# A change to a kernel

A Trainium2 kernel in Tile. Each change is traced through the code before it is run; then its result is given, and at the end why.

## The inputs

From the reference program:

~~~python
D_MODEL = 1024
BATCH = 1
SEQ = 256
DEPTH = 2
N_EVEN = (DEPTH + 1) // 2
N_ODD = DEPTH // 2
D_FF = 2816
N_MOD = 9
EPS = 1e-6
ATT_HEADS = 4
ATT_QK_DIM = 64
ATT_V_DIM = 2 * ATT_QK_DIM
QK_COLS = ATT_HEADS * 2 * ATT_QK_DIM
ATT_WIDTH = ATT_HEADS * ATT_V_DIM
Q_BLOCK = 128
POOL_WINDOWS = (2, 4, 8, 16)
POOL_GROUPS = len(POOL_WINDOWS)
POOL_WIDTH = D_MODEL // 2
POOL_GROUP_DIM = POOL_WIDTH // POOL_GROUPS
AB_IN_WIDTH = 2 * QK_COLS + ATT_WIDTH + POOL_WIDTH
MIX_WIDTH = ATT_WIDTH + POOL_WIDTH
CONV_WIDTH = D_MODEL
CONV_K = 3
DEPTH_2 = 1
ROPE_THETA = 500000.0
NORM_EPS = 1e-6
MLA_HEADS = 8
MLA_NOPE = 64
MLA_ROPE = 32
MLA_V = 64
KV_LORA = 4 * MLA_V
Q_LORA = 3 * KV_LORA
ATTN_Q_BLOCK = 128
MOBA_HEADS = 8
MOBA_HD = 64
MOBA_ROT = MOBA_HD // 4
MOBA_BLOCK = 256
MOBA_TOPK = 3
MOBA_Q_CHUNK = 32
N_GROUPS = 4
EXPERTS_PER_GROUP = 8
N_EXPERTS = N_GROUPS * EXPERTS_PER_GROUP
EXPERT_TOPK = 2
EXPERT_FF = 256
EXPERT_BLOCK = 256
IN_WIDTH = sum(IN_SPLITS)
def setup_inputs(seed=0):
    out = dict(first_inputs(seed))
    for name, value in second_inputs(seed + 1).items():
        if name != "x":
            out[name + "_2"] = value
    return out
def setup_inputs(seed=0):
    import zlib
    import numpy as np
    out = dict(_drawn_inputs(seed))
    spreads = {}
    factors = {'qk_norm_g': 3.026,
     'lambda_q1': 8.0,
     'attn_norm_2': 8.0,
     'q_norm_2': 8.0,
     'kv_norm_2': 8.0,
     'ffn_norm_2': 4.344,
     'b_router_group_2': 7.728,
     'b_router_expert_2': 8.0,
     'final_norm_2': 2.805}
    for name, (base, spread) in spreads.items():
        noise = np.random.default_rng([zlib.crc32(name.encode()), seed]).standard_normal(out[name].shape)
        drawn = base * np.exp(spread * noise) if base else spread * noise
        out[name] = jnp.asarray(drawn.astype(out[name].dtype))
    for name, factor in factors.items():
        out[name] = (out[name] * factor).astype(out[name].dtype)
    return out
~~~

## The kernel

This version passes the check below. Parts that the changes do not touch are left out, as marked.

~~~python
from contextlib import ExitStack
import concourse.bass as bass
import concourse.tile as tile
from concourse import mybir
F32 = mybir.dt.float32
F32R = mybir.dt.float32r
BF16 = mybir.dt.bfloat16
I32 = mybir.dt.int32
AF = mybir.ActivationFunctionType
ALU = mybir.AluOpType
AX = mybir.AxisListType
PSUM = bass.MemoryType.PSUM
P = 128
D = 1024
T = 256
NF = 11
EPS = 1e-6
NRAW = 3
NW = 2
NM8 = 4
CAP = 32
NEG = -1.0e30
BIG = 64.0
VEC = {}
_o = 0
for _n, _w in (("c", 8), ("norm_g", 48), ("b_ada", 144), ("gq", 1), ("gk", 1), ("subln", 1),
               ("pool_scale", 4), ("conv_w", 24), ("attn_norm", 8), ("q_norm", 6), ("kv_norm", 2),
               ("ffn_norm", 8), ("lam", 4), ("br", 36)):
    VEC[_n] = (_o, _w)
    _o += _w
NVEC = _o
CST = {}
_o = 0
for _n, _w in (("ident", 128), ("mask", 128), ("utri", 128), ("iota", 32), ("corr", 64), ("blk", 2)):
    CST[_n] = (_o, _w)
    _o += _w
NCST = _o
class K:
    def __init__(self, tc, A, out, dbg=None):
        self.tc, self.nc, self.A, self.out, self.dbg = tc, tc.nc, A, out, dbg or {}
        self.last_dma = None
    def debug(self, name, t):
        if name in self.dbg:
            self.nc.sync.dma_start(self.dbg[name], t)
    def build(self):
        with ExitStack() as ctx:
            tc = self.tc
            e = ctx.enter_context
            self.cp = e(tc.tile_pool(name="cp", bufs=1))
            self.raw = e(tc.tile_pool(name="raw", bufs=NRAW))
            self.wp = e(tc.tile_pool(name="wp", bufs=NW))
            self.rp = e(tc.tile_pool(name="rp", bufs=1))
            self.m8p = e(tc.tile_pool(name="m8p", bufs=NM8))
            self.tp = e(tc.tile_pool(name="tp", bufs=8))
            self.sp = e(tc.tile_pool(name="sp", bufs=3))
            self.pacc = e(tc.tile_pool(name="pacc", bufs=4, space=PSUM))
            self.pgu = e(tc.tile_pool(name="pgu", bufs=3, space=PSUM))
            self.pmi = e(tc.tile_pool(name="pmi", bufs=1, space=PSUM))
            self.body()
    def t1(self, dt=F32):
        return self.tp.tile([P, T], dt, tag="t1", name="t1", bufs=8)
    def t2(self, dt=F32):
        return self.tp.tile([P, 2 * T], dt, tag="t2", name="t2", bufs=4)
    def pp(self):
        return self.tp.tile([P, 768], F32, tag="pp", name="pp", bufs=2)
    def m8(self, dt=F32):
        t = self.m8p.tile([P, 8, T], dt, tag="m8", name="m8")
        return t[:, 0:4, :], t[:, 4:8, :]
    def gap_begin(self, a, b):
        nc = self.nc
        aH = self.rp.tile([P, 8, T + 2], F32R, tag="xaH", name="xaH")
        aL = self.rp.tile([P, 8, T + 2], F32R, tag="xaL", name="xaL")
        nc.scalar.copy(aH[:, :, T:T + 1], b.unsqueeze(2))
        nc.vector.tensor_tensor(aH[:, :, T + 1:T + 2], b.unsqueeze(2), aH[:, :, T:T + 1].bitcast(F32), op=ALU.subtract)
        return {"a": a, "b": b, "aH": aH, "aL": aL}
    def gap_chunk(self, n, k):
        nc = self.nc
        g = n["a"][:, k:k + 1]
        nc.scalar.activation(n["aH"][:, k, :T], self.xT[:, k, :], AF.Copy, scale=g)
        nc.vector.scalar_tensor_tensor(n["aL"][:, k, :T], self.xT[:, k, :], g, n["aH"][:, k, :T].bitcast(F32),
                                       op0=ALU.mult, op1=ALU.subtract)
    def gap_end(self, n, stat):
        ps = self.rstd_rows(stat)
        rb = self.tp.tile([P, T], F32, tag="rb", name="rb", bufs=1)
        self.nc.scalar.copy(rb, ps[:, :T])
        n["rb"] = rb
        n["h"] = self.h_tiles()
        for k in range(8):
            self.h_chunk(k, n["h"], rb, n["a"], n["b"], k >= 2)
    def pair(self, src0, src1, xH, xL, n, ready=None):
        w = [self.split(src0, 8, T), self.split(src1, 8, T)]
        pss = [self.gu(), self.acc(), self.gu(), self.acc()]
        mm = self.nc.tensor.matmul
        for k in range(8):
            if ready is not None and k % 2 == 0:
                ready(k // 2)
            for i in range(4):
                wh, wl = w[i // 2]
                c = slice((i % 2) * P, (i % 2) * P + P)
                mm(pss[i][:, :n], wh[:, k, c], xH[:, k, :n], start=(k == 0), stop=False, skip_group_check=True)
                mm(pss[i][:, :T], wh[:, k, c], xL[:, k, :T], start=False, stop=False, skip_group_check=True)
                mm(pss[i][:, :n], wl[:, k, c], xH[:, k, :n], start=False, stop=(k == 7), skip_group_check=True)
        return pss
    def gap_fin(self, n, ps):
        nc = self.nc
        col = self.small(1, tag="gc")
        nc.vector.tensor_reduce(col, ps[:, T:T + 2], AX.X, ALU.add)
        t = self.t1()
        nc.vector.tensor_tensor(t, ps[:, :T], n["rb"], op=ALU.mult)
        return t, col
    def a4(self, dt=F32):
        return self.tp.tile([P, 4, T], dt, tag="a4", name="a4", bufs=2)
    def small(self, w, dt=F32, tag="s"):
        return self.sp.tile([P, w], dt, tag=f"{tag}{w}", name=f"sm{w}")
    def acc(self):
        return self.pacc.tile([P, 512], F32, tag="acc", name="acc")
    def gu(self):
        return self.pgu.tile([P, 512], F32, tag="gu", name="gu")
    def mi(self):
        return self.pmi.tile([P, 512], F32, tag="mi", name="mi")
    def set_ring(self, raw, wsp):
        self.ring, self.ri, self.wring, self.wi = raw, 0, wsp, 0
    def slot(self):
        kind = self.ring[self.ri % len(self.ring)]
        self.ri += 1
        if kind == "m8":
            return self.m8p.tile([P, 2048], F32, tag="m8", name="raw")
        return self.raw.tile([P, 2048], F32, tag="raw", name="raw")
    def load(self, src, n=2048):
        r = self.slot()
        self.dma(r[:, :n], src)
        return r
    def dma(self, dst, src):
        d = self.nc.sync.dma_start(dst, src)
        if self.last_dma is not None:
            self.tc.add_manual_dep(d.ins, self.last_dma.name, mybir.DependencyInfo(
                mybir.DependencyClass.NoSync, mybir.DependencyReason.DATA), reason="loads in order")
        self.last_dma = d.ins
    def split(self, src, nk, n):
        r = self.load(src, nk * n)
        if self.wring[self.wi % len(self.wring)] == "mix":
            wh = self.rp.tile([P, 2048], F32R, tag="mixH", name="wh")
            wl = self.rp.tile([P, 2048], F32R, tag="mixL", name="wl")
        else:
            wh = self.wp.tile([P, 2048], F32R, tag="wh", name="wh")
            wl = self.wp.tile([P, 2048], F32R, tag="wl", name="wl")
        self.wi += 1
        w = nk * n
        self.nc.scalar.copy(wh[:, :w], r[:, :w])
        self.nc.vector.tensor_tensor(wl[:, :w], r[:, :w], wh[:, :w].bitcast(F32), op=ALU.subtract)
        v = lambda t: t[:, :w].rearrange("p (k n) -> p k n", k=nk)
        return v(wh), v(wl)
    def mm3(self, out, wh, wl, xh, xl, start, stop):
        mm = self.nc.tensor.matmul
        mm(out, wh, xh, start=start, stop=False, skip_group_check=True)
        mm(out, wh, xl, start=False, stop=False, skip_group_check=True)
        mm(out, wl, xh, start=False, stop=stop, skip_group_check=True)
    def v(self, name, i=0, n=None):
        o, w = VEC[name]
        return self.vec[:, o + i:o + i + (w - i if n is None else n)]
    def k(self, name, i=0, n=None):
        o, w = CST[name]
        return self.cst[:, o + i:o + i + (w - i if n is None else n)]
    def mod_col(self, l, i):
        return self.sp.tile([P, 8], F32, tag=f"mod{i}", name="col", bufs=2)
    def bias(self, l, i):
        o = VEC["b_ada"][0] + (l * 9 + i) * 8
        return self.vec[:, o:o + 8]
    def rows_to_col(self, ps, l, i):
        nc = self.nc
        ev = self.t1()
        nc.vector.tensor_copy(ev, ps[:, :T])
        pt = self.gu()
        for h in range(2):
            nc.tensor.transpose(pt[:, h * P:h * P + P], ev[:, h * P:h * P + P], self.ident)
        col = self.mod_col(l, i)
        src = pt[:, :T].rearrange("p (h j z) -> p h j z", h=2, j=4)[:, :, :, 0]
        nc.vector.tensor_tensor(col.rearrange("p (j h) -> p h j", h=2), src, self.bias(l, i).rearrange("p (j h) -> p h j", h=2), op=ALU.add)
        return col
    def gemv_mm(self, l, i, ps):
        nc = self.nc
        for t in range(4):
            g = self.load(self.A["w_ada"][l * 9 + i - 2, t]).rearrange("p (k n) -> p k n", k=2)
            for kk in range(2):
                k = 2 * t + kk
                for j in range(4):
                    nc.tensor.matmul(ps[32 * j:32 * j + 32, :T], self.cpad[:, k, :], g[:, kk, T * j:T * j + T],
                                     start=(k == 0), stop=(k == 7), skip_group_check=True,
                                     tile_position=(0, 32 * j))
            yield
    def gemv_pieces(self, l, i, res):
        ps = self.gu()
        yield from self.gemv_mm(l, i, ps)
        res[(l, i)] = self.rows_to_col(ps, l, i)
    def gemv_steps(self, l, i, res):
        nc = self.nc
        acc = self.tp.tile([P, 1088], F32, tag="u", name="gacc", bufs=2)[:, :D]
# ... lines 198 to 213 left out
    def first_cols(self, i, q, col):
        nc = self.nc
        g = self.load(self.A["w_ada0"][i, q]).rearrange("p (k n) -> p k n", k=8)
        ps = self.acc()
# ... lines 218 to 222 left out
        ev = self.t1()
        nc.vector.tensor_copy(ev, ps[:, :T])
        pt = self.acc()
        for h in range(2):
            nc.tensor.transpose(pt[:, h * P:h * P + P], ev[:, h * P:h * P + P], self.ident)
        o = col[:, 2 * q:2 * q + 2]
        s2 = self.small(2, tag="fc")
        nc.vector.tensor_reduce(s2, pt[:, :T].rearrange("p (h j z) -> p h j z", h=2, j=4)[:, :, :, 0], AX.X, ALU.add)
        nc.vector.tensor_tensor(o, s2, self.bias(0, i)[:, 2 * q:2 * q + 2], op=ALU.add)
    def scale_col(self, l, n, col):
        a = self.sp.tile([P, 8], F32, tag="acol", name="acol", bufs=4)
        self.nc.vector.scalar_tensor_tensor(a, col, 1.0, self.v("norm_g", (l * 3 + n) * 8, 8), op0=ALU.add, op1=ALU.mult)
        return a
    def sq_add(self, src, stat, fold=False, last=False):
        nc = self.nc
        s = self.tp.tile([P, 512], F32, tag="sq", name="sq", bufs=3)
        nc.scalar.activation(s, src, AF.Square)
        if stat and not last:
            nc.gpsimd.tensor_tensor(stat[0][0], stat[0][0], s, op=ALU.add)
        else:
            stat.append([s, 2])
        if fold:
            t = stat[0][0]
            nc.gpsimd.tensor_tensor(t[:, :T], t[:, :T], t[:, T:], op=ALU.add)
            stat[0][1] = 1
    def col_sum(self, stat):
        st = self.mi()
        pieces = [(s, h) for s, hs in stat for h in range(hs)]
        for n, (s, h) in enumerate(pieces):
            for tt in range(2):
                self.nc.tensor.matmul(st[:, tt:tt + 1], s[:, h * T + tt * P:h * T + tt * P + P], self.ones[:, :1],
                                      start=(n == 0 and tt == 0), stop=(n == len(pieces) - 1), skip_group_check=True)
        return st
    def rsqrt(self, st, n, w=2):
        nc = self.nc
        ms = self.small(w)
        nc.vector.tensor_scalar(ms, st, 1.0 / n, EPS, op0=ALU.mult, op1=ALU.add)
        r = self.small(w, tag="r")
        nc.gpsimd.tensor_tensor(r, ms, self.mhalf[:, :w], op=ALU.pow)
        return r
    def bcast(self, rcol, ps=None):
        ps = self.mi() if ps is None else ps
        for tt in range(2):
            self.nc.tensor.transpose(ps[:, tt * P:tt * P + P], rcol[:, tt:tt + 1].to_broadcast([P, P]), self.ident)
        return ps
    def h_tiles(self):
        return (self.rp.tile([P, 8, T], F32R, tag="hH", name="hH"), self.rp.tile([P, 8, T], F32R, tag="hL", name="hL"))
    def rstd_rows(self, stat):
        return self.bcast(self.rsqrt(self.col_sum(stat)[:, :2], D))
    def h_chunk(self, k, h, rb, a, b, pool=False):
        nc = self.nc
        hH, hL = h
        t, f = self.t1(), self.t1()
        (nc.gpsimd if pool else nc.vector).tensor_tensor(t, self.xT[:, k, :], rb[:, :T], op=ALU.mult)
        if k % 2 == 0:
            nc.scalar.activation(hH[:, k, :], t, AF.Identity, bias=b[:, k:k + 1], scale=a[:, k:k + 1])
            nc.vector.tensor_scalar(f, t, a[:, k:k + 1], b[:, k:k + 1], op0=ALU.mult, op1=ALU.add)
        else:
            nc.scalar.activation(f, t, AF.Identity, bias=b[:, k:k + 1], scale=a[:, k:k + 1])
            nc.scalar.copy(hH[:, k, :], f)
        nc.vector.tensor_tensor(hL[:, k, :], f, hH[:, k, :].bitcast(F32), op=ALU.subtract)
    def split_act(self, src, oH, oL):
        nc = self.nc
        nc.scalar.copy(oH, src)
        nc.vector.tensor_tensor(oL, src, oH.bitcast(F32), op=ALU.subtract)
    def add_res(self, d, srcs, g, stat, nxt=None):
        nc = self.nc
        for j in range(2):
            x = self.xT[:, 2 * d + j, :]
            if g is None:
                nc.vector.tensor_tensor(x, srcs[j], x, op=ALU.add)
            else:
                nc.vector.scalar_tensor_tensor(x, srcs[j], g[:, 2 * d + j:2 * d + j + 1], x, op0=ALU.mult, op1=ALU.add)
        self.sq_add(self.xT[:, 2 * d:2 * d + 2, :].rearrange("p a b -> p (a b)"), stat, d == 2, d == 3)
        if nxt is not None:
            for j in range(2):
                self.gap_chunk(nxt, 2 * d + j)
    def ffn(self, l, j, n, steps, count, ready=None):
        nc = self.nc
        hH, hL = n["h"]
        accs = []
        prev = None
        per = [4 * count * (i + 1) // 8 - 4 * count * i // 8 for i in range(8)]
        def down(prev, p, last):
            aH, aL = prev
            wh, wl = self.split(self.A["ffn_wd"][l, j, p], 2, D)
            if p == 0:
                accs.extend(self.acc() for _ in range(4))
            order = ([(f, d) for f in range(2) for d in range(8)] if not last
                     else [(f, d) for d in range(8) for f in range(2)])
            for f, d in order:
                self.mm3(accs[d // 2][:, (d % 2) * T:(d % 2) * T + T], wh[:, f, d * P:d * P + P], wl[:, f, d * P:d * P + P],
                         aH[:, f, :], aL[:, f, :], start=(p == 0 and f == 0 and d % 2 == 0), stop=(last and f == 1))
        for p in range(NF):
            a4 = self.a4(F32R)
            aH, aL = a4[:, 0:2, :], a4[:, 2:4, :]
            if p == 0:
                g, u = self.A["ffn_wg"][l, j, 0], self.A["ffn_wu"][l, j, 0]
                pss = self.pair(g, u, hH, hL, T, ready) if ready else self.pair(g, u, n["aH"], n["aL"], T + 2)
            else:
                gh, gl = self.split(self.A["ffn_wg"][l, j, p], 8, T)
                uh, ul = self.split(self.A["ffn_wu"][l, j, p], 8, T)
            for f in range(2):
                s, a = self.t1(), self.t1()
                if p > 0:
                    ps = self.gu()
                    c = slice(f * P, f * P + P)
                    for z, (wh, wl) in enumerate(((gh, gl), (uh, ul))):
                        for k in range(8):
                            self.mm3(ps[:, z * T:z * T + T], wh[:, k, c], wl[:, k, c], hH[:, k, :], hL[:, k, :],
                                     start=(k == 0 and z == 0), stop=(k == 7))
                    pg, pu = ps[:, :T], ps[:, T:]
                elif ready:
                    pg, pu = pss[f][:, :T], pss[2 + f][:, :T]
                if p == 0 and not ready:
                    tg, cg = self.gap_fin(n, pss[f])
                    nc.scalar.activation(s, tg, AF.Silu, bias=cg[:, 0:1])
                    tu, cu = self.gap_fin(n, pss[2 + f])
                    nc.vector.scalar_tensor_tensor(a, tu, cu[:, 0:1], s, op0=ALU.add, op1=ALU.mult)
                else:
                    nc.scalar.activation(s, pg, AF.Silu)
                    nc.vector.tensor_tensor(a, s, pu, op=ALU.mult)
                self.split_act(a, aH[:, f, :], aL[:, f, :])
            if prev is not None:
                down(prev, p - 1, False)
            prev = (aH, aL)
            if p >= 2:
                for _ in range(per[min(p - 2, len(per) - 1)]):
                    next(steps, None)
        for _ in steps:
            pass
        down(prev, NF - 1, True)
        return accs
    def ffn_res(self, accs, g, nxt):
        hg = self.sp.tile([P, 8], F32, tag="hg", name="hg", bufs=2)
        self.nc.vector.tensor_scalar(hg, g, 0.5, None, op0=ALU.mult)
        stat = []
        for d in range(4):
            self.add_res(d, (accs[d][:, :T], accs[d][:, T:]), hg, stat, nxt)
        return stat
    def proj_pieces(self, src, nk, cols, xH, xL, evac):
        wh, wl = self.split(src, nk, cols)
        ps = self.gu()
        for f in range(cols // P):
            for k in range(nk):
                self.mm3(ps[:, f * T:f * T + T], wh[:, k, f * P:f * P + P], wl[:, k, f * P:f * P + P],
                         xH[:, k, :], xL[:, k, :], start=(k == 0 and f == 0), stop=(k == nk - 1))
            if f == cols // P - 1:
                evac(ps)
            yield
    def proj(self, src, nk, cols, xH, xL):
        got = []
        for _ in self.proj_pieces(src, nk, cols, xH, xL, got.append):
            pass
        return got[0]
    def tok_pieces(self, src, nk, cols, xH, xL, evac):
        wh, wl = self.split(src, nk, cols)
        ps = self.gu()
        for tt in range(2):
            c = slice(tt * P, tt * P + P)
            for k in range(nk):
                self.mm3(ps[:, tt * cols:tt * cols + cols], xH[:, k, c], xL[:, k, c], wh[:, k, :], wl[:, k, :],
                         start=(k == 0 and tt == 0), stop=(k == nk - 1))
            if tt == 1:
                evac(ps)
            yield
    def proj_tok(self, src, nk, cols, xH, xL):
        got = []
        for _ in self.tok_pieces(src, nk, cols, xH, xL, got.append):
            pass
        return got[0]
    def outproj(self, name, nk, xH, xL, g, order=None, nxt=None):
        order = list(range(nk)) if order is None else order
        stat = []
        for d in range(4):
            wh, wl = self.split(self.A[name][d], nk, T)
            pss = []
            for f in range(2):
                ps = self.acc()
                for i, k in enumerate(order):
                    self.mm3(ps[:, :T], wh[:, k, f * P:f * P + P], wl[:, k, f * P:f * P + P],
                             xH[:, k, :], xL[:, k, :], start=(i == 0), stop=(i == nk - 1))
                pss.append(ps[:, :T])
            self.add_res(d, pss, g, stat, nxt)
        return stat
    def mixer0(self, n, filler, steps, res):
        nc, A = self.nc, self.A
        hH, hL = n["h"]
        (qg, kr), (vt, sq0), (sq1, dT), (oS, osq) = self.m8(), self.m8(), self.m8(), self.m8()
        sq = (sq0, sq1)
        st = self.mi()
        gqk = self.small(1)
        nc.vector.tensor_tensor(gqk, self.v("gq"), self.v("gk"), op=ALU.mult)
        pss = self.pair(A["w_in_ab"][0], A["w_in_ab"][1], n["aH"], n["aL"], T + 2)
        for i in range(4):
            t, c = self.gap_fin(n, pss[i])
            nc.vector.tensor_scalar(qg[:, i, :], t, c[:, 0:1], gqk[:, 0:1], op0=ALU.add, op1=ALU.mult)
            nc.scalar.activation(sq0[:, i, :], t, AF.Square, bias=c[:, 0:1])
        next(steps, None)
        for i in range(2):
            ps = self.proj(A["w_in_ab"][2 + i], 8, T, hH, hL)
            self.wring, self.wi = ["w"], 0
            nc.vector.tensor_copy(kr[:, 2 * i:2 * i + 2, :].rearrange("p a b -> p (a b)"), ps)
            nc.scalar.activation(sq1[:, 2 * i:2 * i + 2, :].rearrange("p a b -> p (a b)"), ps, AF.Square)
            next(steps, None)
        rs = []
        for qk in range(2):
            for tt in range(2):
                for hd in range(4):
                    o = qk * 16 + tt * 8 + hd * 2
                    nc.tensor.matmul(st[:, o:o + 2], sq[qk][:, hd, tt * P:tt * P + P], self.k("blk"),
                                     start=True, stop=True, skip_group_check=True)
            rs.append(self.rsqrt(st[:, qk * 16:qk * 16 + 16], 64, 16))
        for _ in steps:
            pass
        def v_evac(i):
            def f(ps):
                nc.scalar.copy(vt.rearrange("p (t a) b -> p t (a b)", t=2)[:, :, i * T:i * T + T],
                               ps.rearrange("p (t b) -> p t b", t=2))
            return f
# ... lines 443 to 455 left out
        for tt in range(2):
# ... lines 457 to 463 left out
        uT = self.tp.tile([P, 4, 272], F32, tag="u", name="uT", bufs=2)
        nc.gpsimd.memset(uT[:, :, 0:16], 0.0)
        mixH = self.rp.tile([P, 8, T], F32R, tag="mixH", name="mixH")
        mixL = self.rp.tile([P, 8, T], F32R, tag="mixL", name="mixL")
# ... lines 468 to 470 left out
        def u_evac(i):
            def f(ps):
                nc.scalar.copy(uT[:, 2 * i:2 * i + 2, 16:], ps.rearrange("p (a b) -> p a b", a=2))
            return f
        def pool(g):
            cur = uT[:, g, :]
            for i in range(g + 1):
                s = 1 << i
                nx = self.t2()[:, :272]
                nc.gpsimd.memset(nx[:, 0:16], 0.0)
                nc.vector.tensor_tensor(nx[:, 16:], cur[:, 16:], cur[:, 16 - s:272 - s], op=ALU.add)
                cur = nx
            nc.vector.tensor_tensor(cur[:, 16:32], cur[:, 16:32], self.k("corr", g * 16, 16), op=ALU.mult)
            nc.vector.scalar_tensor_tensor(dT[:, g, :], cur[:, 16:], 1.0 / (2 << g), uT[:, g, 16:], op0=ALU.mult, op1=ALU.subtract)
        def pool_mm(g):
            ps = self.gu()
            nc.tensor.matmul(ps[:, :T], pw[:, g * P:g * P + P], dT[:, g, :], start=True, stop=True)
            sc = self.v("pool_scale", g, 1)
            nc.scalar.activation(mixH[:, 4 + g, :], ps[:, :T], AF.Copy, scale=sc)
            nc.vector.scalar_tensor_tensor(mixL[:, 4 + g, :], ps[:, :T], sc, mixH[:, 4 + g, :].bitcast(F32),
                                           op0=ALU.mult, op1=ALU.subtract)
        def pools():
            for g in range(4):
                pool(g)
                pool_mm(g)
            yield
# ... lines 497 to 557 left out
        def chain(*gs):
            for g in gs:
                yield from g
# ... lines 561 to 568 left out
    def pipeline(heads, fill):
        live, todo = [], list(heads)
        while live or todo:
            if todo:
                live.append(todo.pop(0))
            live = [h for h in live if next(h, "end") != "end"]
            next(fill, None)
    def mixer1(self, n, steps):
        nc, A = self.nc, self.A
        hH, hL = n["h"]
        o = VEC["conv_w"][0]
        for d in range(4):
            cs = self.t2()
            if d == 0:
                pss = self.pair(A["w_in_c"][4], A["w_in_c"][8], n["aH"], n["aL"], T + 2)
            else:
                pc = self.proj(A["w_in_c"][4 + d], 8, T, hH, hL)
                nc.scalar.copy(cs, pc)
                next(steps, None)
                px = self.proj(A["w_in_c"][8 + d], 8, T, hH, hL)
            next(steps, None)
            vp = self.pp()[:, :516].rearrange("p (a b) -> p a b", a=2)
            nc.gpsimd.memset(vp[:, :, 0:2], 0.0)
            if d == 0:
                for a in range(2):
                    tc_, cc = self.gap_fin(n, pss[a])
                    tx, cx = self.gap_fin(n, pss[2 + a])
                    nc.scalar.activation(cs[:, a * T:a * T + T], tc_, AF.Identity, bias=cc[:, 0:1])
                    nc.vector.scalar_tensor_tensor(vp[:, a, 2:], tx, cx[:, 0:1], cs[:, a * T:a * T + T], op0=ALU.add, op1=ALU.mult)
            else:
                nc.vector.tensor_tensor(vp[:, :, 2:], cs.rearrange("p (a b) -> p a b", a=2), px.rearrange("p (a b) -> p a b", a=2), op=ALU.mult)
            ys = []
            for a in range(2):
                k = 2 * d + a
                w = [self.vec[:, o + j * 8 + k:o + j * 8 + k + 1] for j in range(3)]
                y = self.t1()
                nc.scalar.activation(y, vp[:, a, 0:T], AF.Copy, scale=w[0])
                nc.vector.scalar_tensor_tensor(y, vp[:, a, 1:T + 1], w[1], y, op0=ALU.mult, op1=ALU.add)
                nc.vector.scalar_tensor_tensor(y, vp[:, a, 2:T + 2], w[2], y, op0=ALU.mult, op1=ALU.add)
                ys.append(y)
            pb = self.proj(A["w_in_c"][d], 8, T, hH, hL)
            if d == 0:
                self.wring, self.wi = ["w"], 0
                mixH = self.rp.tile([P, 8, T], F32R, tag="mixH", name="mixH")
                mixL = self.rp.tile([P, 8, T], F32R, tag="mixL", name="mixL")
            for a in range(2):
                nc.vector.tensor_tensor(ys[a], ys[a], pb[:, a * T:a * T + T], op=ALU.mult)
                self.split_act(ys[a], mixH[:, 2 * d + a, :], mixL[:, 2 * d + a, :])
            next(steps, None)
        for _ in steps:
            pass
        return mixH, mixL
# ... lines 621 to 624 left out
        for tt in range(2):
# ... lines 626 to 630 left out
        for tt in range(2):
# ... lines 632 to 640 left out
        for tt in range(2):
# ... lines 642 to 644 left out
        ri = self.small(2, tag="ri")
        nc.vector.reciprocal(ri, sm)
        for tt in range(2):
# ... lines 648 to 667 left out
    def block2(self, stat):
        nc, A = self.nc, self.A
        hH, hL = self.h_tiles()
# ... lines 671 to 675 left out
        rope = self.raw.tile([P, 2048], F32, tag="raw", name="rope")
# ... lines 677 to 681 left out
        rb = self.tp.tile([P, T], F32, tag="rb", name="rb", bufs=1)
# ... lines 683 to 685 left out
        cqH = self.rp.tile([P, 8, T], F32R, tag="mixH", name="cqH")
        cqL = self.rp.tile([P, 8, T], F32R, tag="mixL", name="cqL")
        def comp(i, norm, H, L, sq):
            ps = self.proj(A["w_in"][i], 8, T, hH, hL)
            for a in range(2):
                g = self.v(norm[0], norm[1] + a, 1)
                nc.scalar.activation(H[:, a, :], ps[:, a * T:a * T + T], AF.Copy, scale=g)
                nc.vector.scalar_tensor_tensor(L[:, a, :], ps[:, a * T:a * T + T], g, H[:, a, :].bitcast(F32), op0=ALU.mult, op1=ALU.subtract)
            self.sq_add(ps, sq)
        def comb(sq, n):
            st = self.col_sum(sq)
            ms = self.small(2)
            r2 = self.small(2, tag="r2")
            nc.vector.tensor_tensor(r2, rcol, rcol, op=ALU.mult)
            nc.vector.scalar_tensor_tensor(ms, st[:, :2], 1.0 / n, r2, op0=ALU.mult, op1=ALU.mult)
            nc.vector.tensor_scalar(ms, ms, EPS, None, op0=ALU.add)
            r = self.small(2, tag="r")
            nc.gpsimd.tensor_tensor(r, ms, self.mhalf[:, :2], op=ALU.pow)
            c = self.sp.tile([P, 2], F32, tag=f"comb{n}", name="comb", bufs=1)
            nc.vector.tensor_tensor(c, r, rcol, op=ALU.mult)
            return c
# ... lines 707 to 709 left out
        def moba(i):
            dst = qb if i < 2 else kb
            ps = self.proj(A["w_in"][4 + i], 8, T, hH, hL)
            x = self.t2()
            nc.scalar.copy(x, ps)
            for a in range(2):
                xa = x[:, a * T:a * T + T]
                s = self.t1()
                nc.vector.stream_shuffle(s, xa, m8)
                nc.vector.tensor_tensor(xa, xa, rt[:, 2, :], op=ALU.mult)
                nc.vector.tensor_tensor(s, s, rt[:, 3, :], op=ALU.mult)
                nc.vector.tensor_tensor(dst[:, 2 * (i % 2) + a, :], xa, s, op=ALU.add)
        sq = []
# ... lines 723 to 732 left out
        ps = self.gu()
# ... lines 734 to 741 left out
        krope = self.tp.tile([P, T], F32, tag="krope", name="krope", bufs=1)
# ... lines 743 to 748 left out
        rk = self.tp.tile([P, T], F32, tag="rk", name="rk", bufs=1)
# ... lines 750 to 754 left out
            def f(ps):
                if i < 2:
                    for a in range(2):
                        for z in range(2):
                            nc.scalar.copy(Q[i][0:64, 2 * a + z, :], ps[64 * z:64 * z + 64, a * T:a * T + T])
                    return
                for a in range(2):
                    x = self.t1()
                    nc.scalar.copy(x, ps[:, a * T:a * T + T])
                    s = self.t1()
                    nc.vector.stream_shuffle(s, x, m16)
                    nc.vector.tensor_tensor(x, x, rt[:, 0, :], op=ALU.mult)
                    nc.vector.tensor_tensor(s, s, rt[:, 1, :], op=ALU.mult)
                    for j in range(4):
                        nc.vector.tensor_tensor(Q[a][64:96, j, :], x[32 * j:32 * j + 32], s[32 * j:32 * j + 32], op=ALU.add)
# ... lines 770 to 793 left out
        def gate_evac(z, i, j):
            def f(pg):
                if i == 0 and j == 0:
                    gt.extend(self.m8())
                nc.vector.tensor_tensor(gt[2 * z + i][:, 2 * j:2 * j + 2, :], pg.rearrange("p (a b) -> p a b", a=2),
                                        rb.unsqueeze(1).to_broadcast([P, 2, T]), op=ALU.mult)
            return f
        def chain():
            for i in range(3):
                yield from self.proj_pieces(A["w_uq"][i], 6, T, cqH, cqL, q_evac(i))
            yield from kv()
            for z in range(2):
                for i in range(2):
                    for j in range(2):
                        yield from self.proj_pieces(A["w_in"][10 + 4 * z + 2 * i + j], 8, T, hH, hL, gate_evac(z, i, j))
        ox = [self.rp.tile([P, 8, T + 2], F32R, tag=t, name="o") for t in ("xaH", "xaL")]
# ... lines 810 to 824 left out
        mH = self.rp.tile([P, 8, T], F32R, tag="mixH", name="mH")
        mL = self.rp.tile([P, 8, T], F32R, tag="mixL", name="mL")
# ... lines 827 to 847 left out
    def first_index(self, val, mx, n, shape, iota):
        nc = self.nc
        eq = self.sp.tile([P] + shape, F32, tag=f"eq{n}", name="eq", bufs=2)
        nc.vector.tensor_tensor(eq, val, mx.to_broadcast([P] + shape), op=ALU.is_equal)
        c = self.sp.tile([P] + shape, F32, tag=f"cd{n}", name="cd", bufs=2)
        nc.vector.scalar_tensor_tensor(c, eq, -BIG, iota, op0=ALU.mult, op1=ALU.add)
        ix = self.sp.tile([P, 2, 1], F32, tag="ix", name="ix", bufs=2)
        nc.vector.tensor_reduce(ix, c, AX.X, ALU.min)
        oh = self.sp.tile([P] + shape, F32, tag=f"oh{n}", name="oh", bufs=2)
        nc.vector.tensor_tensor(oh, c, ix.to_broadcast([P] + shape), op=ALU.is_equal)
        return oh
    def moe(self, stat):
        nc, tc, A = self.nc, self.tc, self.A
        wr = self.tp.tile([P, 8, 36], F32, tag="wr", name="wr", bufs=1)
        nc.sync.dma_start(wr.rearrange("p a b -> p (a b)"), A["w_router"])
        fbY = self.m8p.tile([P, 2048], F32, tag="m8", name="fbY")
# ... lines 864 to 869 left out
        def fetch(upto):
            while state["n"] < min(upto, len(order)):
# ... lines 872 to 876 left out
                if kind == "raw":
                    t = self.raw.tile([P, 2048], F32, tag="raw", name="ex")
                elif kind == "m8":
                    t = self.m8p.tile([P, 2048], F32, tag="m8", name="ex")
                elif kind in ("wh", "wl"):
                    t = self.wp.tile([P, 2048], F32, tag=kind, name="ex")
                else:
                    t = self.rp.tile([P, 2048], F32, tag=kind, name="ex")
                self.dma(t, src)
                self.exq[(g, i)] = t
                state["n"] += 1
        fetch(len(kinds))
        o = VEC["ffn_norm"][0]
        xtok = self.rp.tile([P, 2, D], F32, tag="mixH", name="xtok")
        xres = self.rp.tile([P, 2, D], F32, tag="mixL", name="xres")
        lg = self.mi()
        for k in range(8):
            y = self.t1()
            nc.scalar.activation(y, self.xT[:, k, :], AF.Copy, scale=self.vec[:, o + k:o + k + 1])
            for tt in range(2):
                nc.tensor.matmul(lg[:, tt * 36:tt * 36 + 36], y[:, tt * P:tt * P + P], wr[:, k, :],
                                 start=(k == 0 and tt == 0), stop=(k == 7), skip_group_check=True)
        lgs = self.sp.tile([P, 72], F32, tag="lgs", name="lgs", bufs=1)
        nc.vector.tensor_copy(lgs, lg[:, :72])
        rcol = self.rsqrt(self.col_sum(stat)[:, :2], D)
        L = self.sp.tile([P, 2, 36], F32, tag="L", name="L", bufs=1)
        for tt in range(2):
# ... lines 904 to 912 left out
        G, E = L[:, :, 0:4], L[:, :, 4:36]
        st = lambda w, tag, b=1: self.sp.tile([P, 2, w], F32, tag=tag, name=tag, bufs=b)
# ... lines 915 to 923 left out
        em = self.sp.tile([P, 2, 8, 4], F32, tag="em", name="em", bufs=1)
        for tt in range(2):
# ... lines 926 to 953 left out
        SEL, W = st(32, "SEL"), st(32, "W")
        for tt in range(2):
# ... lines 956 to 959 left out
        selb = self.sp.tile([P, 2, 32], BF16, tag="selb", name="selb", bufs=1)
# ... lines 961 to 980 left out
        accs = [self.acc() for _ in range(4)]
        def prep(g):
            R = self.t2()
# ... lines 984 to 987 left out
            SR = R[:, T:]
            SW = self.t1()
# ... lines 990 to 1048 left out
        for tt in range(2):
# ... lines 1050 to 1062 left out
    def overflow(self, mxi, rank, W, rcol, xres):
        nc, tc, A = self.nc, self.tc, self.A
        n = nc.values_load(mxi[0:1, 0:1], min_val=0, max_val=T, skip_runtime_bounds_check_because="a count of tokens")
        with tc.If(n > CAP):
            wov = self.sp.tile([P, 2, 32], F32, tag="wov", name="wov", bufs=1)
# ... lines 1068 to 1074 left out
            for ex in range(32):
# ... lines 1076 to 1078 left out
                for z, nm in enumerate(("w_exp_gate", "w_exp_up")):
                    w = self.rp.tile([P, 8, T], F32, tag="hL", name="ow")
# ... lines 1081 to 1090 left out
                w = self.rp.tile([P, 8, T], F32, tag="hL", name="ow").rearrange("p a b -> p (a b)")
# ... lines 1092 to 1102 left out
    def body(self):
        nc, A = self.nc, self.A
        self.vec = self.cp.tile([P, NVEC], F32, name="vec")
        self.cst = self.cp.tile([P, NCST], F32, name="cst")
        nc.sync.dma_start(self.vec, A["vecs"])
        nc.sync.dma_start(self.cst, A["cst"])
        self.xT = self.cp.tile([P, 8, T], F32, name="xT")
        nc.sync.dma_start(self.xT.rearrange("p a b -> p (a b)"), A["x"])
        self.ident = self.k("ident")
        self.ones = self.cp.tile([P, P], F32, name="ones")
        nc.vector.memset(self.ones, 1.0)
        self.mhalf = self.cp.tile([P, 32], F32, name="mhalf")
        nc.vector.memset(self.mhalf, -0.5)
        bt = self.cp.tile([P, 4, P], BF16, name="bt")
# ... lines 1117 to 1119 left out
        self.cpad = self.cp.tile([P, 8, 32], F32, name="cpad")
        nc.vector.memset(self.cpad, 0.0)
        nc.scalar.activation(self.cpad[:, :, 0], self.v("c"), AF.Silu)
        ffn_ring = (["raw"] * NRAW + ["m8"] * NM8, ["w", "w", "mix"])
        self.set_ring(*ffn_ring)
        stat = []
# ... lines 1126 to 1128 left out
        a0 = self.sp.tile([P, 8], F32, tag="acol", name="acol", bufs=4)
        rb = self.rstd_rows(stat)
        h = self.h_tiles()
        def ready(q):
            for i in (1, 0):
                self.first_cols(i, q, m[(0, i)])
            c = slice(2 * q, 2 * q + 2)
            nc.vector.scalar_tensor_tensor(a0[:, c], m[(0, 1)][:, c], 1.0, self.v("norm_g", 2 * q, 2), op0=ALU.add, op1=ALU.mult)
            for k in (2 * q, 2 * q + 1):
                self.h_chunk(k, h, rb, a0, m[(0, 0)])
        def steps(*ids):
            for i in ids:
                yield from self.gemv_steps(*i, m)
        plan = [[(0, 2), (0, 3), (0, 4), (0, 5)], [], [(0, 8), (1, 0), (1, 1), (1, 2)],
                [(1, 3), (1, 4), (1, 5), (1, 6)], [], [(1, 8)]]
        begin = lambda l, i: self.gap_begin(self.scale_col(l, i, m[(l, 3 * i + 1)]), m[(l, 3 * i)])
        n = {"h": h}
        for l in range(2):
            accs = self.ffn(l, 0, n, steps(*plan[3 * l]), len(plan[3 * l]), ready if l == 0 else None)
            if l == 0:
                self.set_ring(["raw"], ["w", "w", "mix"])
            n = begin(l, 1)
            self.gap_end(n, self.ffn_res(accs, m[(l, 2)], n))
            self.debug(f"x{l}a", self.xT)
            if l == 1:
                self.set_ring(*ffn_ring)
            if l == 0:
                mh, ml = self.mixer0(n, [(0, 7)], self.gemv_pieces(0, 6, m), m)
            else:
                mh, ml = self.mixer1(n, self.gemv_pieces(1, 7, m))
            n = begin(l, 2)
            self.gap_end(n, self.outproj("w_out_c" if l else "w_out_ab", 8, mh, ml, m[(l, 5)],
                                         None if l else [0, 1, 2, 3, 4, 5, 6, 7], n))
            self.debug(f"x{l}b", self.xT)
            self.set_ring(*ffn_ring)
            accs = self.ffn(l, 1, n, steps(*plan[3 * l + 2]), len(plan[3 * l + 2]))
            n = begin(1, 0) if l == 0 else None
            stat = self.ffn_res(accs, m[(l, 8)], n)
            if l == 0:
                self.gap_end(n, stat)
            self.debug(f"x{l}c", self.xT)
        self.set_ring(["raw"], ["w"])
        stat = self.block2(stat)
        self.debug("x2", self.xT)
        self.moe(stat)
def _layout(i):
    import numpy as np
    f = np.float32
    def kp(w):
        w = np.asarray(w)
        s = w.shape
        return np.swapaxes(w.reshape(s[:-2] + (s[-2] // P, P, s[-1])), -3, -2)
    def grans(w, n):
        w = kp(w)
        k = w.shape[1]
        return w.reshape(P, k, -1, n).transpose(2, 0, 1, 3).reshape(-1, P, k * n)
    def cols(v):
        v = np.asarray(v)
        return v.reshape(-1, P).T
# ... lines 1188 to 1223 left out
    def put(n, a):
        b, w = VEC[n]
        vec[:a.shape[0], b:b + w] = a
# ... lines 1227 to 1243 left out
    cst = np.zeros((P, NCST), f)
    def putc(n, a):
        b, w = CST[n]
        cst[:, b:b + w] = a
    r = np.arange(P)
    putc("ident", (r[:, None] == r[None, :]).astype(f))
    putc("mask", np.where(r[None, :] > r[:, None], f(NEG), f(0)))
    putc("utri", (r[:, None] < r[None, :]).astype(f))
    putc("iota", np.broadcast_to(np.arange(32, dtype=f), (P, 32)))
    corr = np.stack([f(w) / np.minimum(np.arange(16) + 1, w).astype(f) for w in (2, 4, 8, 16)])
    putc("corr", np.broadcast_to(corr.reshape(-1), (P, 64)))
    putc("blk", np.stack([r < 64, r >= 64], 1).astype(f))
    o["cst"] = cst
    def tables(rot):
        half = rot // 2
        inv = np.power(f(500000.0), -np.arange(half, dtype=f) / f(half)).astype(f)
        ang = np.arange(T, dtype=f)[:, None] * inv[None, :]
        return np.cos(ang).astype(f).T, np.sin(ang).astype(f).T
    c, s = tables(32)
    C1, S1 = np.tile(np.concatenate([c, c]), (4, 1)), np.tile(np.concatenate([-s, s]), (4, 1))
    c, s = tables(16)
    C2 = np.tile(np.concatenate([c, c, np.ones((48, T), f)]), (2, 1))
    S2 = np.tile(np.concatenate([-s, s, np.zeros((48, T), f)]), (2, 1))
    o["rope"] = np.concatenate([C1, S1, C2, S2], 1)
    return {k: np.ascontiguousarray(a) for k, a in o.items()}
def kernel(**inputs):
# ... lines 1270 to 1274 left out
    arrays, A = {}, {}
    for name, a in _layout(inputs).items():
        arrays[f"in_{name}_dram"] = a
        A[name] = nc.dram_tensor(f"in_{name}_dram", a.shape, _mybir.dt.from_np(a.dtype), kind="ExternalInput").ap()
    out = nc.dram_tensor("out_0_dram", (T, D), F32, kind="ExternalOutput").ap()
# ... lines 1280 to 1284 left out
~~~

## The check

Each version is built for the chip and then run in the instruction-level simulator with its race detector on. The run must end, and the outputs must be finite and agree with the reference within bounds. A version can fail by a data race, a semaphore race, a deadlock, NaN or inf, wrong values, a read of memory that it has not written, or a refusal by the build. The simulator fills memory that was never written with NaN and refuses most reads of bytes that still belong to an earlier tile. Tile gives a tile its slot at its first write; tiles of one tag take their slots in the order in which the code first writes them, while other ready work may be reordered; a deadlock over slots is found when the kernel is built. The race detector takes semaphore waits and drains, with what follows from them, as order. Queue order serves between TensorE's matmuls and transposes, except in the row-tile case below; on another engine it does not order a compute instruction's write after an earlier compute instruction's read, whatever the distance. It also counts as data races, when nothing orders them, two engines on one PSUM bank and 32-partition quadrant, reads included; two matmuls from different row tiles of one tiling mode into one bank and quadrant; and two Pool instructions in which different Q7 cores both read or both write the same 16 partitions, the cores being counted from each operand's start partition. A wait on an engine's compute instruction covers its earlier compute instructions. Most reads of SBUF or PSUM bytes last written under another tensor's name are refused, padding included.

## Change 1, to the kernel above

~~~diff
--- before.py
+++ after.py
@@ -31,7 +31,7 @@
 NVEC = _o
 CST = {}
 _o = 0
-for _n, _w in (("ident", 128), ("mask", 128), ("utri", 128), ("iota", 32), ("corr", 64), ("blk", 2)):
+for _n, _w in (("ident", 128), ("mask", 128), ("utri", 128), ("iota", 32), ("corr", 64), ("blk", 2), ("first", 1)):
     CST[_n] = (_o, _w)
     _o += _w
 NCST = _o
@@ -39,6 +39,7 @@
     def __init__(self, tc, A, out, dbg=None):
         self.tc, self.nc, self.A, self.out, self.dbg = tc, tc.nc, A, out, dbg or {}
         self.last_dma = None
+        self.ring = self.wring = None
     def debug(self, name, t):
         if name in self.dbg:
             self.nc.sync.dma_start(self.dbg[name], t)
@@ -79,8 +80,10 @@
         nc.scalar.activation(n["aH"][:, k, :T], self.xT[:, k, :], AF.Copy, scale=g)
         nc.vector.scalar_tensor_tensor(n["aL"][:, k, :T], self.xT[:, k, :], g, n["aH"][:, k, :T].bitcast(F32),
                                        op0=ALU.mult, op1=ALU.subtract)
-    def gap_end(self, n, stat):
-        ps = self.rstd_rows(stat)
+    def gap_pair(self, src0, src1, n):
+        return self.pair(src0, src1, n["aH"], n["aL"], T + 2, lambda q: self.gap_end(n) if q == 3 else None)
+    def gap_end(self, n):
+        ps = self.rstd_rows(n["stat"])
         rb = self.tp.tile([P, T], F32, tag="rb", name="rb", bufs=1)
         self.nc.scalar.copy(rb, ps[:, :T])
         n["rb"] = rb
@@ -119,7 +122,10 @@
     def mi(self):
         return self.pmi.tile([P, 512], F32, tag="mi", name="mi")
     def set_ring(self, raw, wsp):
-        self.ring, self.ri, self.wring, self.wi = raw, 0, wsp, 0
+        if raw != self.ring:
+            self.ring, self.ri = raw, 0
+        if wsp != self.wring:
+            self.wring, self.wi = wsp, 0
     def slot(self):
         kind = self.ring[self.ri % len(self.ring)]
         self.ri += 1
@@ -233,26 +239,30 @@
         a = self.sp.tile([P, 8], F32, tag="acol", name="acol", bufs=4)
         self.nc.vector.scalar_tensor_tensor(a, col, 1.0, self.v("norm_g", (l * 3 + n) * 8, 8), op0=ALU.add, op1=ALU.mult)
         return a
-    def sq_add(self, src, stat, fold=False, last=False):
-        nc = self.nc
-        s = self.tp.tile([P, 512], F32, tag="sq", name="sq", bufs=3)
-        nc.scalar.activation(s, src, AF.Square)
-        if stat and not last:
-            nc.gpsimd.tensor_tensor(stat[0][0], stat[0][0], s, op=ALU.add)
-        else:
-            stat.append([s, 2])
-        if fold:
-            t = stat[0][0]
-            nc.gpsimd.tensor_tensor(t[:, :T], t[:, :T], t[:, T:], op=ALU.add)
-            stat[0][1] = 1
+    def sq_add(self, src, stat):
+        s = self.tp.tile([P, 512], F32, tag="sq", name="sq", bufs=4)
+        self.nc.scalar.activation(s, src, AF.Square)
+        stat.append(s)
+        if len(stat) == 2:
+            self.sq_sum(stat, 0, 4)
+    def sq_sum(self, stat, lo, hi):
+        if lo == 0:
+            self.st = self.mi()
+        for n in range(lo, hi):
+            j = n % 4
+            self.nc.tensor.matmul(self.st[32 * j:32 * j + 32, :T], self.ones[:, :32], stat[n // 2][:, (n % 2) * T:(n % 2) * T + T],
+                                  start=(n < 4), stop=True, skip_group_check=True, tile_position=(0, 32 * j))
     def col_sum(self, stat):
-        st = self.mi()
-        pieces = [(s, h) for s, hs in stat for h in range(hs)]
-        for n, (s, h) in enumerate(pieces):
-            for tt in range(2):
-                self.nc.tensor.matmul(st[:, tt:tt + 1], s[:, h * T + tt * P:h * T + tt * P + P], self.ones[:, :1],
-                                      start=(n == 0 and tt == 0), stop=(n == len(pieces) - 1), skip_group_check=True)
-        return st
+        n = 2 * len(stat)
+        self.sq_sum(stat, 4 if n > 2 else 0, n)
+        rows = 32 * min(n, 4)
+        ev = self.t1()
+        self.nc.vector.tensor_copy(ev[:rows], self.st[:rows, :T])
+        cs = self.mi()
+        for tt in range(2):
+            self.nc.tensor.matmul(cs[:, tt:tt + 1], ev[:rows, tt * P:tt * P + P], self.k("first")[:rows],
+                                  start=(tt == 0), stop=True, skip_group_check=True)
+        return cs
     def rsqrt(self, st, n, w=2):
         nc = self.nc
         ms = self.small(w)
@@ -293,13 +303,12 @@
                 nc.vector.tensor_tensor(x, srcs[j], x, op=ALU.add)
             else:
                 nc.vector.scalar_tensor_tensor(x, srcs[j], g[:, 2 * d + j:2 * d + j + 1], x, op0=ALU.mult, op1=ALU.add)
-        self.sq_add(self.xT[:, 2 * d:2 * d + 2, :].rearrange("p a b -> p (a b)"), stat, d == 2, d == 3)
+        self.sq_add(self.xT[:, 2 * d:2 * d + 2, :].rearrange("p a b -> p (a b)"), stat)
         if nxt is not None:
             for j in range(2):
                 self.gap_chunk(nxt, 2 * d + j)
     def ffn(self, l, j, n, steps, count, ready=None):
         nc = self.nc
-        hH, hL = n["h"]
         accs = []
         prev = None
         per = [4 * count * (i + 1) // 8 - 4 * count * i // 8 for i in range(8)]
@@ -318,7 +327,8 @@
             aH, aL = a4[:, 0:2, :], a4[:, 2:4, :]
             if p == 0:
                 g, u = self.A["ffn_wg"][l, j, 0], self.A["ffn_wu"][l, j, 0]
-                pss = self.pair(g, u, hH, hL, T, ready) if ready else self.pair(g, u, n["aH"], n["aL"], T + 2)
+                pss = self.pair(g, u, *n["h"], T, ready) if ready else self.gap_pair(g, u, n)
+                hH, hL = n["h"]
             else:
                 gh, gl = self.split(self.A["ffn_wg"][l, j, p], 8, T)
                 uh, ul = self.split(self.A["ffn_wu"][l, j, p], 8, T)
@@ -407,13 +417,12 @@
         return stat
     def mixer0(self, n, filler, steps, res):
         nc, A = self.nc, self.A
-        hH, hL = n["h"]
         (qg, kr), (vt, sq0), (sq1, dT), (oS, osq) = self.m8(), self.m8(), self.m8(), self.m8()
         sq = (sq0, sq1)
-        st = self.mi()
         gqk = self.small(1)
         nc.vector.tensor_tensor(gqk, self.v("gq"), self.v("gk"), op=ALU.mult)
-        pss = self.pair(A["w_in_ab"][0], A["w_in_ab"][1], n["aH"], n["aL"], T + 2)
+        pss = self.gap_pair(A["w_in_ab"][0], A["w_in_ab"][1], n)
+        hH, hL = n["h"]
         for i in range(4):
             t, c = self.gap_fin(n, pss[i])
             nc.vector.tensor_scalar(qg[:, i, :], t, c[:, 0:1], gqk[:, 0:1], op0=ALU.add, op1=ALU.mult)
@@ -421,11 +430,12 @@
         next(steps, None)
         for i in range(2):
             ps = self.proj(A["w_in_ab"][2 + i], 8, T, hH, hL)
-            self.wring, self.wi = ["w"], 0
+            self.set_ring(self.ring, ["w"])
             nc.vector.tensor_copy(kr[:, 2 * i:2 * i + 2, :].rearrange("p a b -> p (a b)"), ps)
             nc.scalar.activation(sq1[:, 2 * i:2 * i + 2, :].rearrange("p a b -> p (a b)"), ps, AF.Square)
             next(steps, None)
         rs = []
+        st = self.mi()
         for qk in range(2):
             for tt in range(2):
                 for hd in range(4):
@@ -575,12 +585,12 @@
             next(fill, None)
     def mixer1(self, n, steps):
         nc, A = self.nc, self.A
-        hH, hL = n["h"]
         o = VEC["conv_w"][0]
         for d in range(4):
             cs = self.t2()
             if d == 0:
-                pss = self.pair(A["w_in_c"][4], A["w_in_c"][8], n["aH"], n["aL"], T + 2)
+                pss = self.gap_pair(A["w_in_c"][4], A["w_in_c"][8], n)
+                hH, hL = n["h"]
             else:
                 pc = self.proj(A["w_in_c"][4 + d], 8, T, hH, hL)
                 nc.scalar.copy(cs, pc)
@@ -608,7 +618,7 @@
                 ys.append(y)
             pb = self.proj(A["w_in_c"][d], 8, T, hH, hL)
             if d == 0:
-                self.wring, self.wi = ["w"], 0
+                self.set_ring(self.ring, ["w"])
                 mixH = self.rp.tile([P, 8, T], F32R, tag="mixH", name="mixH")
                 mixL = self.rp.tile([P, 8, T], F32R, tag="mixL", name="mixL")
             for a in range(2):
@@ -889,7 +899,7 @@
         o = VEC["ffn_norm"][0]
         xtok = self.rp.tile([P, 2, D], F32, tag="mixH", name="xtok")
         xres = self.rp.tile([P, 2, D], F32, tag="mixL", name="xres")
-        lg = self.mi()
+        lg = self.gu()
         for k in range(8):
             y = self.t1()
             nc.scalar.activation(y, self.xT[:, k, :], AF.Copy, scale=self.vec[:, o + k:o + k + 1])
@@ -1146,28 +1156,25 @@
         for l in range(2):
             accs = self.ffn(l, 0, n, steps(*plan[3 * l]), len(plan[3 * l]), ready if l == 0 else None)
             if l == 0:
-                self.set_ring(["raw"], ["w", "w", "mix"])
+                self.set_ring(["raw"] * NRAW, ffn_ring[1])
             n = begin(l, 1)
-            self.gap_end(n, self.ffn_res(accs, m[(l, 2)], n))
+            n["stat"] = self.ffn_res(accs, m[(l, 2)], n)
             self.debug(f"x{l}a", self.xT)
-            if l == 1:
-                self.set_ring(*ffn_ring)
             if l == 0:
                 mh, ml = self.mixer0(n, [(0, 7)], self.gemv_pieces(0, 6, m), m)
             else:
                 mh, ml = self.mixer1(n, self.gemv_pieces(1, 7, m))
             n = begin(l, 2)
-            self.gap_end(n, self.outproj("w_out_c" if l else "w_out_ab", 8, mh, ml, m[(l, 5)],
-                                         None if l else [0, 1, 2, 3, 4, 5, 6, 7], n))
+            n["stat"] = self.outproj("w_out_c" if l else "w_out_ab", 8, mh, ml, m[(l, 5)],
+                                     None if l else [0, 1, 2, 3, 4, 5, 6, 7], n)
             self.debug(f"x{l}b", self.xT)
             self.set_ring(*ffn_ring)
             accs = self.ffn(l, 1, n, steps(*plan[3 * l + 2]), len(plan[3 * l + 2]))
-            n = begin(1, 0) if l == 0 else None
-            stat = self.ffn_res(accs, m[(l, 8)], n)
-            if l == 0:
-                self.gap_end(n, stat)
+            n = begin(1, 0) if l == 0 else {}
+            n["stat"] = self.ffn_res(accs, m[(l, 8)], n if l == 0 else None)
             self.debug(f"x{l}c", self.xT)
-        self.set_ring(["raw"], ["w"])
+        stat = n["stat"]
+        self.set_ring(["raw"] * NRAW, ["w"])
         stat = self.block2(stat)
         self.debug("x2", self.xT)
         self.moe(stat)
@@ -1253,6 +1260,7 @@
     corr = np.stack([f(w) / np.minimum(np.arange(16) + 1, w).astype(f) for w in (2, 4, 8, 16)])
     putc("corr", np.broadcast_to(corr.reshape(-1), (P, 64)))
     putc("blk", np.stack([r < 64, r >= 64], 1).astype(f))
+    putc("first", (r % 32 == 0).astype(f)[:, None])
     o["cst"] = cst
     def tables(rot):
         half = rot // 2
~~~

### Trace

1. Hunks in order.
- `CST` gains `("first", 1)`, so `NCST` goes 482 to 483.
- `self.ring = self.wring = None`; `set_ring` resets a ring only when its list differs.
- `gap_pair` calls `gap_end` from inside `pair` at q == 3; `gap_end` reads `n["stat"]`.
- `sq_add`, `sq_sum`, `col_sum` now sum on TensorE into 32-row strips of one `mi` bank. Tag `sq` goes from 3 to 4 bufs.
- `add_res` drops two arguments.
- `ffn`, `mixer0`, `mixer1` take `n["h"]` after the pair; `st = self.mi()` in `mixer0` moves down.
- `lg` in `moe` moves from `mi` to `gu`.
- `body` keeps `n["stat"]` and changes the rings. `_layout` fills `first`.

2. The new constant. The column written by `putc("first", (r % 32 == 0)...[:, None])` is 128 by 1 at offset 482. The DRAM shape follows `a.shape`, the tile is `[P, NCST]`, and one DMA fills all 483 columns. Every byte read by `self.k("first")[:rows]` is therefore loaded.

3. `sq_sum`, full case with 8 pieces. At the second `sq_add`, `sq_sum(stat, 0, 4)` issues n = 0..3: stationary `ones[:, :32]` (K = 128, M = 32), moving 256 fp32 columns, output rows 32j..32j+31, `start=True`.
Does the start of j = 1 wipe strip 0? The Trainium skill's PSUM page gives the clear as the bank times the quadrants written, so strip 0 keeps its bits.
Pieces 4..7 come from `col_sum` with `start=False` into strips 0..3; those bits are set, so they add. Strip j holds pieces j and j+4, repeated on 32 rows. The earlier `stop=True` has no effect on the bits.
Different column tiles may share a bank; all K are 128, so no second row tile appears. `tile_position=(0, 32 * j)` matches the output's start partition, as in `gemv_mm`.

4. `col_sum` by count.
- Four entries: n = 8, rows = 128.
- Three entries (plausible for the 768-wide norm in `block2`): pieces 0..3 at the second `sq_add`, then `sq_sum(stat, 4, 6)` into strips 0 and 1; rows = 128.
- One entry: n = 2, so `sq_sum(stat, 0, 2)` opens a new tile; rows = 64, and only strips 0 and 1 are written and read.

`ev[:rows]` is written by VectorE from one PSUM input, and the matmul reads the same `ev[:rows]`. With `first` it takes rows 0, 32, 64, 96 once each, giving the token sum on each output partition. `start=(tt == 0)` clears the bank, and column 1 finds its bit clear and overwrites. The values equal the old ones up to rounding.

5. `mi` has one slot. Does a second `mi` tile get written between the opening of `self.st` and its last read?
In `ffn_res` it opens at d = 1; afterwards come `gap_chunk` (no PSUM) and `pair` (only `gu`, `acc`). Then at k = 6 `col_sum` reads `st`, and only then is `cs` written, read by `rsqrt`, and followed by the `bcast` tile. This is a chain of one live tile at a time.
`mixer0` used to take `st` before the pair, but its first write is still after it, and the call now sits after the projections. `rows_to_col` and `gemv_pieces` use `gu`. In `moe`, `lg` would have been written while the `block2` sum was open; `lg = self.gu()` removes that clash.
In the first `ffn`, `rb` is itself the `mi` tile and is read through `ready(3)`; the next `mi` write is in `ffn_res`, after those reads.
The remaining lines of `block2`, `gemv_steps` and `first_cols` are partly left out and are not guessed at.

6. Bank and K = 64 hazards. `st`, `cs` and the broadcast reuse one bank. The VectorE copy waits on the strip matmuls; `cs` waits on that copy by release and through `ev`; the transposes wait on `rsqrt`'s read through `rcol` as well as on the slot. The K = 64 matmul into the bank thus has semaphore order on both sides, so nothing rests on queue order across tile shapes. ScalarE reads the broadcast afterwards, under a wait.

7. `gap_end` inside `pair`. The lambda gives None for q = 0, 1, 2 and runs at k = 6. By then `n["stat"]` is set: the four `body` assignments sit before each `mixer` or `ffn` call, and the first `ffn` takes the `ready` branch with `n = {"h": h}`.
`gap_fin` needs `n["rb"]`, and it is called after `pair` returns. `hH, hL = n["h"]` follows the pair in all three places; in `ffn` it is bound at p = 0 and used from p = 1.
Could PE order make a cycle? The strip matmuls wait on `sq` tiles produced in `add_res`, and pair matmuls k = 6, 7 wait on `gap_chunk`; neither producer needs the pair's results. `h_chunk` writes `hH` after the earlier phase's readers, and `xT` is not rewritten until a later `add_res`. Its two `t1` tiles per chunk free in order among 8 slots.

8. `sq` slots. Four entries of one sum fit 4 bufs even if none is freed. Entries 0 and 1 are freed by `sq_sum(…, 0, 4)`, the last two by `col_sum` before the next sum needs them. `stat` now holds bare tiles; its printed readers, `sq_sum` and `col_sum`, agree. The opening `sq_add` calls in `body` are left out; `comp` shows the two-argument form.

9. Rings. `["raw"] * NRAW` and `["raw"]` pick the same tag each time. For `wi`, each `ffn` splits 2 + 20 + 11 = 33 times, a multiple of 3. `mixer0` therefore starts at 33 (w, w, mix) as it would from 0; `mixer1` starts at 66, also w, w, mix. In each, `set_ring(self.ring, ["w"])` precedes the `mixH` output tile, so that tile is not claimed as a weight slot while holding results. `ri` carrying on in l = 1 only shifts raw against `m8`; `mixer1` keeps no `m8` tile. While `mixer0` holds all four, the ring is raw only.

10. Space. Growth is 2048 bytes for `sq` plus 4 for `cst`. Before the change the printed tiles are: `cp` 13,988; `raw` 24,576; `wp` 32,768; `rp` 49,280; `m8p` 32,768; `tp` 49,792. These sum to 203,172, and 205,224 after, against roughly 212,992 usable. The small `sp` tiles and any hidden tags come on top, so the full total cannot be formed. PSUM stays at 4 + 3 + 1 = 8 banks.

11. Weighing. No fault is certain in the printed lines. The riskiest new access is the strip sum kept open in the single `mi` slot across a phase boundary. It is closed by `lg = self.gu()` and by `ev` being copied before `cs` is written. Residual doubts are the space total and an unseen `mi` user. The forecast is a pass.

Verdict before the run: it passes the check (chance of passing: 82 in 100).

### Result

The version passed the check.

## Why change 1 passed

A near version deadlocked:

~~~text
DeadlockException: Deadlock detected!
Tile mi_13720 (needed by I-13723, InstMatmult from kernel.py::907) is waiting for a slot of tag 'mi' (without tag= or offset=, a tile's tag is its name) of pool 'pmi' (bufs=1); all of that tag's slots are held by mi_13563.
Tile t1_13759 (needed by I-13760, InstTensorCopy from kernel.py::260) is waiting for a slot of tag 't1' (without tag= or offset=, a tile's tag is its name) of pool 'tp' (bufs=8); all of that tag's slots are held by t1_13721, t1_13725, t1_13729, t1_13733, t1_13737, t1_13741, t1_13745, t1_13749.
[cut]
~~~

From that version to this one:

~~~diff
--- before.py
+++ after.py
@@ -900,5 +900,5 @@
         xtok = self.rp.tile([P, 2, D], F32, tag="mixH", name="xtok")
         xres = self.rp.tile([P, 2, D], F32, tag="mixL", name="xres")
-        lg = self.mi()
+        lg = self.gu()
         for k in range(8):
             y = self.t1()
~~~

The place most likely to break is the single `mi` slot. `sq_add` now opens `self.st` at the second entry, through `self.sq_sum(stat, 0, 4)`, and that tile stays live until `col_sum` copies it into `ev`. Another `mi` tile whose first write comes in between waits for that slot, and in `moe` the router logits come between the two.

The near version wrote `lg = self.mi()` there. Its message says `mi_13720`, needed by a matmul, waits while `mi_13563` holds the only slot; those are likely `lg` and the open `self.st`. The copy `I-13760`, likely that of `ev`, waits for a `t1` slot, and eight `t1` tiles hold all eight. They are likely the eight `y` of the router loop, whose readers are the matmuls into `lg`. So `lg` waits for `st`, `st` for the `ev` copy, `ev` for a `y`, and each `y` for `lg`.

`lg = self.gu()` takes a slot of another pool, so the `y` tiles drain and `ev` gets one. The deciding rule is in the message and the code: a tile waits at its first write until a slot of its tag is released. Before the change `col_sum` opened its own `mi` tile after `lgs` had been copied, so nothing was open across `lg`.

On a chip. No chip run of this version is shown, and a pass in the simulator leaves that open.

The trace in hindsight. The forecast was right. Step 5 decided it: it asked which `mi` tile is first written while `self.st` is open, and named `lg`. It did not add the `t1` half of the cycle, eight `y` tiles in eight slots.

Step 7 is false in "the four `body` assignments": the code has three `n["stat"] =` lines, one after the first `ffn`, one on `outproj`, one after the second `ffn`. The sums recount: 203,172 and 205,224 bytes, 33 splits, column 482.

Step 4's three-entry case was a guess. Steps 5 and 8 left open the unprinted lines of `block2`, `gemv_steps`, `first_cols` and `body`. The pass settles the space doubt and the unseen `mi` user for the build and simulator.

To carry over. When a change opens an accumulator in a one-slot PSUM tag earlier and reads it later, list every tile of that tag first written in between. Check too whether the closing read needs a slot held by tiles that wait on that later tile.
